# A change to a kernel

A Trainium2 kernel in Tile for eight cores. Each change is traced through the code before it is run; then its result is given, and at the end why.

## The inputs

From the reference program:

~~~python
D_MODEL = 2048
BATCH = 1
SEQ = 256
DEPTH = 1
HEAD_DIM = 64
ATTN_WIDTH = D_MODEL // 2
N_Q_HEADS = ATTN_WIDTH // HEAD_DIM
N_KV_HEADS = N_Q_HEADS // 4
GQA_GROUP = N_Q_HEADS // N_KV_HEADS
N_BRANCH = 3
CMP_LEN = 32
CMP_STRIDE = 16
CMP_OVERLAP = CMP_LEN // CMP_STRIDE
SLC_LEN = 64
SLC_TOPK = 16
WINDOW = 512
Q_BLOCK = 64
CONV_CHANNELS = D_MODEL - ATTN_WIDTH
CONV_TAPS = 31
D_MIX = ATTN_WIDTH + CONV_CHANNELS
D_FF = ((8 * D_MODEL // 3 + 255) // 256) * 256
FFN_CONV_TAPS = 3
N_BUCKETS = 32
MAX_DISTANCE = 128
NORM_EPS = 1e-6
NEG_INF = -1e30
Q_COLS = ATTN_WIDTH
KV_COLS = N_BRANCH * 2 * N_KV_HEADS * HEAD_DIM
GATE_COLS = N_BRANCH * N_Q_HEADS
CONV_IN_COLS = 2 * CONV_CHANNELS
IN_COLS = Q_COLS + KV_COLS + GATE_COLS + CONV_IN_COLS
kernel_name = "hymba_nsa_conformer_convffn"
_drawn_inputs = setup_float32
def setup_float32(seed: int = 0) -> dict:
    key = jax.random.key(0)
    ks = jax.random.split(key, 18)
    f32 = jnp.float32
    nrm = lambda k, shape, s: jax.random.normal(k, shape, f32) * s
    return {
        "x": nrm(ks[0], (BATCH, SEQ, D_MODEL), 1.0),
        "rel_bias": nrm(ks[1], (N_BUCKETS, N_Q_HEADS), 0.5),
        "mix_norm_g": 1.0 + nrm(ks[2], (DEPTH, D_MODEL), 0.02),
        "w_in": nrm(ks[3], (DEPTH, D_MODEL, IN_COLS), D_MODEL ** -0.5),
        "cmp_pos": nrm(ks[4], (DEPTH, 2, CMP_LEN, HEAD_DIM), 0.1),
        "cmp_w1": nrm(ks[5], (DEPTH, 2, CMP_LEN * HEAD_DIM, HEAD_DIM), (CMP_LEN * HEAD_DIM) ** -0.5),
        "cmp_w2": nrm(ks[6], (DEPTH, 2, HEAD_DIM, HEAD_DIM), HEAD_DIM ** -0.5),
        "conv_w": nrm(ks[7], (DEPTH, CONV_TAPS, CONV_CHANNELS), CONV_TAPS ** -0.5),
        "conv_b": nrm(ks[8], (DEPTH, CONV_CHANNELS), 0.01),
        "conv_ln_g": 1.0 + nrm(ks[9], (DEPTH, CONV_CHANNELS), 0.02),
        "conv_ln_b": nrm(ks[10], (DEPTH, CONV_CHANNELS), 0.01),
        "w_out": nrm(ks[11], (DEPTH, D_MIX, D_MODEL), D_MIX ** -0.5),
        "ffn_norm_g": 1.0 + nrm(ks[12], (DEPTH, D_MODEL), 0.02),
        "w_up": nrm(ks[13], (DEPTH, D_MODEL, 2 * D_FF), D_MODEL ** -0.5),
        "ffn_conv_w": nrm(ks[14], (DEPTH, FFN_CONV_TAPS, 2 * D_FF), FFN_CONV_TAPS ** -0.5),
        "ffn_conv_b": nrm(ks[15], (DEPTH, 2 * D_FF), 0.01),
        "w_down": nrm(ks[16], (DEPTH, D_FF, D_MODEL), D_FF ** -0.5),
        "final_norm_g": 1.0 + nrm(ks[17], (D_MODEL,), 0.02),
    }
def setup_float32(seed=0):
    import zlib
    import numpy as np
    out = dict(_drawn_inputs(seed))
    spreads = {}
    factors = {'mix_norm_g': 5.15,
     'conv_b': 19.758,
     'conv_ln_g': 18.777,
     'conv_ln_b': 38.337,
     'ffn_norm_g': 4.195,
     'ffn_conv_b': 21.42,
     'final_norm_g': 22.551,
     'cmp_pos': 3.05}
    for name, (base, spread) in spreads.items():
        noise = np.random.default_rng([zlib.crc32(name.encode()), seed]).standard_normal(out[name].shape)
        drawn = base * np.exp(spread * noise) if base else spread * noise
        out[name] = __import__('jax').numpy.asarray(drawn.astype(out[name].dtype))
    for name, factor in factors.items():
        out[name] = (out[name] * factor).astype(out[name].dtype)
    return out
def setup_inputs():
    return {k: jnp.asarray(v).astype(jnp.bfloat16) for k, v in setup_float32(0).items()}
~~~

## The kernel

This version passes the check below. Parts that the changes do not touch are left out, as marked.

~~~python
import math
import ml_dtypes
import numpy as np
import concourse.bass as bass
import concourse.tile as tile
from concourse import mybir
BF = mybir.dt.bfloat16
F32 = mybir.dt.float32
ALU = mybir.AluOpType
ACT = mybir.ActivationFunctionType
AX = mybir.AxisListType
GROUPS = [list(range(8))]
EPS = 1e-6
NEG = -1e30
D = 2048
KT = 16
QC = 128
KVC = 192
FFH = 704
NB = 32
def input_shard_spec():
    ax = ("core_a", "core_b", "hbm")
    return {
        "rel_bias": (None, ax),
        "conv_w": (None, None, ax),
        "conv_b": (None, ax),
        "conv_ln_g": (None, ax),
        "conv_ln_b": (None, ax),
    }
def _buckets(dist):
    n = np.maximum(dist, 0)
    nf = np.maximum(n, 1).astype(np.float32)
    half = NB // 2
    ratio = np.log(nf / np.float32(half)).astype(np.float32) / np.float32(math.log(128 / half))
    large = np.minimum(half + (ratio * np.float32(NB - half)).astype(np.int32), NB - 1)
    return np.where(n < half, n, large)
def _const_bf16():
    c = np.zeros((128, 640), np.float32)
    c[:, 0:128] = np.eye(128)
    c[:, 128:256] = np.eye(128)[::-1]
    dist = 255 - np.arange(384)
    buck = _buckets(dist)
    for m in range(384):
        if dist[m] >= 0:
            c[buck[m], 256 + m] = 1.0
        else:
            c[32, 256 + m] = 1.0
    return c.astype(ml_dtypes.bfloat16)
def _const_f32():
    c = np.zeros((128, 132), np.float32)
    grp = np.arange(128) // 8
    c[:, 0:128] = (grp[:, None] == grp[None, :]).astype(np.float32) / 2048.0
    c[:, 128] = (np.arange(128) >= 31).astype(np.float32)
    c[:, 129] = EPS * 256.0
    return c
def kernel(tc: tile.TileContext, ins: dict, outs: list) -> None:
    nc = tc.nc
    V, S, G, T, Y = nc.vector, nc.scalar, nc.gpsimd, nc.tensor, nc.sync
    cb_d = nc.inline_tensor(_const_bf16(), name="const_b")
    cf_d = nc.inline_tensor(_const_f32(), name="const_f")
    rscr = nc.dram_tensor("rscr", [2, 384], BF)
    x_d = ins["x"][0]
    win = ins["w_in"][0].rearrange("(k p) n -> p k n", p=128)
    wup_d = ins["w_up"][0].rearrange("(k p) n -> p k n", p=128)
    out_d = outs[0][0]
    E_ = mybir.EngineType
    ORDERED = {E_.PE, E_.DVE, E_.Activation, E_.Pool, E_.SP}
# ... lines 68 to 71 left out
    ):
        def st(name, shape, dt=BF, tag=None, bufs=1):
            if tag:
                return sb.tile(shape, dt, name=name, tag=tag, bufs=bufs)
            return sb.tile(shape, dt, name=name)
        turn = [0]
        def bank(shape, dt=F32, name="bank", at=None):
            if at is None:
                at = (turn[0] + 2) % 8
                turn[0] += 1
            return pp.tile(shape, dt, name=name, tag=f"bank{at}")
        def mm(out, lhsT, rhs, start, stop):
            return T.matmul(out, lhsT=lhsT, rhs=rhs, start=start, stop=stop, skip_group_check=True)
        def gate_on(load, inst):
            tc.add_manual_dep(load.ins, inst.ins.name,
                              mybir.DependencyInfo(mybir.DependencyClass.Sync, mybir.DependencyReason.DATA),
                              reason="leave the DMA engines to the exchange")
        ident = st("ident", [128, 128])
        anti_t = st("anti", [128, 128])
        onehot_t = st("onehot", [33, 384])
        cf = st("cf", [128, 4], F32)
        anti = anti_t[:]
        onehot = onehot_t[:]
        valid0 = cf[:, 0:1]
        kvm = st("kvm", [128, 2, 8, 64])
        kva = st("kva", [128, 2, 8, 64])
        stm = [st(f"stm{t}", [128, 6], F32) for t in range(2)]
        sta = [st(f"sta{t}", [128, 8, 6], F32) for t in range(2)]
        mixA = [st(f"mixA{t}", [128, 128]) for t in range(2)]
        mixB = [st(f"mixB{t}", [128, 128]) for t in range(2)]
        gA = [st(f"gA{t}", [128, 8, 128]) for t in range(2)]
        gB = [st(f"gB{t}", [128, 8, 128]) for t in range(2)]
        h2m = [st(f"h2m_{j}", [128, 2, 128]) for j in range(2)]
# ... lines 105 to 109 left out
        fw = (130, 64, 67)
        fo = [st(f"fo_{j}", [128, w], F32) for j, w in enumerate(fw)]
        fa0 = st("fa_0", [128, 8, 130], F32)
        fa1 = st("fa_1", [128, 8, 131], F32)
        fa = [fa0[:], fa1[:, :, 0:64], fa1[:, :, 64:131]]
        coll = tc.collective(
            replica_groups=GROUPS,
            shared_outs=[kva[:], sta[0][:], sta[1][:], gA[0][:], gA[1][:], gB[0][:], gB[1][:], h2a[:], ssa1[:]]
            + [a[0:64] if i == 5 else a[:] for i, a in enumerate(acta)] + fa,
            sems=22,
        )
        with coll as cc, tc.manual_schedule(engines=ORDERED):
            xt = [st(f"x_{t}", [128, D], tag="xo", bufs=2) for t in range(2)]
            Y.dma_start(out=xt[0][:], in_=x_d[0:128, :])
            Y.dma_start(out=ident[:], in_=cb_d[:, 0:128])
            gmr = st("gmr", [16, 128])
            Y.dma_start(out=gmr[:], in_=ins["mix_norm_g"][0].rearrange("(k p) -> k p", p=128))
            Y.dma_start(out=onehot, in_=cb_d[0:33, 256:640])
            Y.dma_start(out=xt[1][:], in_=x_d[128:256, :])
            pid = Y.partition_id()
            gpid = G.partition_id()
            kind = (pid + 7) // 8 + (pid + 6) // 8 + (pid // 4) * 2 - (pid + 2) // 8 + ((pid + 1) // 8) * 2
            wkv = st("wkv", [128, KT, 256], tag="wo")
            for i in range(4):
                Y.dma_start(out=wkv[:, 4 * i:4 * i + 4, :],
                            in_=win[:, 4 * i:4 * i + 4, bass.ds(kind * 256 + 1024, 256)])
            Y.dma_start(out=anti, in_=cb_d[:, 128:256])
            Y.dma_start(out=cf[:], in_=cf_d[:, 128:132])
            wq = st("wq", [128, KT, QC], tag="wq")
            for i in range(4):
                Y.dma_start(out=wq[:, 4 * i:4 * i + 4, :],
                            in_=win[:, 4 * i:4 * i + 4, bass.ds(pid * QC, QC)])
            wcv = st("wcv", [128, KT, 256], tag="wA")
            wcv_loads = []
            wg = st("wg", [128, KT, 6])
            for i, hh in ((0, 0), (0, 1), (1, 1), (2, 1), (3, 1), (1, 0), (2, 0), (3, 0), (-1, 0)):
                if i < 0:
                    wcv_loads.append(Y.dma_start(out=wg[:], in_=win[:, :, bass.ds(pid * 6 + 2560, 6)]))
                else:
                    wcv_loads.append(
                        Y.dma_start(out=wcv[:, 4 * i:4 * i + 4, 128 * hh:128 * hh + 128],
                                    in_=win[:, 4 * i:4 * i + 4, bass.ds(pid * 128 + (2608 + 1024 * hh), 128)]))
            w1 = st("w1", [128, 32, 128], tag="wB")
            w2k = st("w2k", [128, 128])
            w2v = st("w2v", [128, 64])
            relx = st("relx", [33, 2])
            ssx = st("ssx", [128, 2, 2], F32)
            mh = st("mh", [128, 2], F32)
            qz = st("qz", [128, 2, 256])
            hs = st("hs", [128, 384])
            pc = st("pc", [128, 2, 128])
            up = st("up", [128, 30 + 256])
            sc = st("sc", [128, 2, 2, 15], F32)
            ones = st("ones", [128, 128])
            warm = st("warm", [128, 1], F32)
            V.memset(ones[:], 1.0)
            V.memset(warm[:], 0.0)
            S.activation(out=warm[:], in_=warm[:], func=ACT.Exp)
            V.memset(relx[32:33, :], NEG)
            V.memset(ssx[:], 0.0)
            V.memset(mh[:], -0.5)
            for i in range(2):
                Y.dma_start(out=w1[64 * i:64 * i + 64, :, 64 * i:64 * i + 64],
                            in_=ins["cmp_w1"][0, i].rearrange("(l d) e -> d l e", d=64))
            wo = st("wo", [128, KT, 256], tag="wo")
            wo_d = ins["w_out"][0].rearrange("(k p) n -> p k n", p=128)
            Y.dma_start(out=wo[:, 0:8, :], in_=wo_d[:, 0:8, bass.ds(pid * 256, 256)])
            xres = st("xres", [128, 2, 256])
            gffr = st("gffr", [2, 128])
            Y.dma_start(out=gffr[:], in_=ins["ffn_norm_g"][0, bass.ds(pid * 256, 256)].rearrange("(c p) -> c p", c=2))
            wol = Y.dma_start(out=wo[:, 8:16, :], in_=wo_d[:, 8:16, bass.ds(pid * 256, 256)])
            wpa = st("wpa", [128, KT, 2, 256])
            wpb = st("wpb", [128, KT, 2, 448])
            wup_loads = []
            for k in range(0, KT, 4):
                for hh in (1, 0):
                    wup_loads.append(
                        Y.dma_start(out=wpa[:, k:k + 4, hh, :],
                                    in_=wup_d[:, k:k + 4, bass.ds(pid * FFH + 5632 * hh, 256)]))
            for k in range(0, KT, 2):
                for hh in (1, 0):
                    wup_loads.append(
                        Y.dma_start(out=wpb[:, k:k + 2, hh, :],
                                    in_=wup_d[:, k:k + 2, bass.ds(pid * FFH + 5632 * hh + 256, 448)]))
            gfi = st("gfi", [128, 256])
            Y.dma_start(out=gfi[:], in_=ins["final_norm_g"][bass.ds(pid * 256, 256)].unsqueeze(0).to_broadcast([128, 256]))
            cvr = st("cvr", [34, 128])
            posr = st("posr", [32, 2, 64])
# ... lines 198 to 206 left out
            rsx = st("rsx", [128, 2], F32)
            rsh = st("rsh", [128, 2], F32)
            xj = st("xj", [128, D], tag="xno")
            xj2 = st("xj2", [128, D], tag="xno")
            xT = st("xT", [128, KT, 256], tag="xT")
            H = 960
            bw0 = bank([128, 4, 128])
            b0 = bank([128, 128], BF)
            xb = [[bank([128, 4, 128], BF) for _ in range(4)], [bank([128, 6, 128], BF) for _ in range(3)]]
            def xslot(t, k):
                return xb[0][k // 4][:, k % 4, :] if t == 0 else xb[1][k // 6][:, k % 6, :]
            def xpose(t):
                for k in range(KT):
                    T.transpose(xslot(t, k), xt[t][:, k * 128:(k + 1) * 128], ident[:])
            def evac(t):
                T_ = slice(t * 128, (t + 1) * 128)
                n = (4, 6)[t]
                for k in range(12, 16) if t == 0 else range(6):
                    S.activation(out=xT[:, k, T_], in_=xslot(t, k), func=ACT.Copy, scale=gmT[:, k:k + 1])
                for b in range(3) if t == 0 else (1, 2):
                    k0, k1 = n * b, min(n * b + n, 16)
                    V.tensor_tensor(out=xT[:, k0:k1, T_], in0=xb[t][b][:, 0:k1 - k0, :],
                                    in1=gmT[:, k0:k1].unsqueeze(2).to_broadcast([128, k1 - k0, 128]), op=ALU.mult)
            for _ in range(7):
                mm(bw0[:], ones[:], ones[:].unsqueeze(1).to_broadcast([128, 4, 128]), True, True)
            S.activation(out=xj[:], in_=xt[0][:], func=ACT.Square, accum_out=ssx[:, 0, 0:1])
            T.transpose(b0[:, 0:16], gmr[:], ident[0:16, 0:16])
            V.tensor_copy(gmT[:], b0[:, 0:16])
            ssm = st("ssm", [128, 2], F32)
            def rs_x(t):
                C = slice(t, t + 1)
                if t:
                    V.tensor_tensor(out=ssx[:, 1, 0:1], in0=ssx[:, 1, 0:1], in1=ssx[:, 1, 1:2], op=ALU.add)
                V.tensor_scalar(out=ssm[:, C], in0=ssx[:, t, 0:1], scalar1=1.0 / D, scalar2=EPS, op0=ALU.mult,
                                op1=ALU.add)
                G.tensor_tensor(out=rsx[:, C], in0=ssm[:, C], in1=mh[:, C], op=ALU.pow)
            xpose(0)
# ... lines 244 to 263 left out
            def kv0(k0, k1):
                for k in range(k0, k1):
                    mm(bkv0[:], xT[:, k, 0:128], wkv[:, k, :], k == 0, k == KT - 1)
            def kv1(n0, n1):
                for n in range(n0, n1):
                    k = seq1[n]
                    for e in range(2):
                        mm(bkv1[e][:], xT[:, k, 128:256], wkv[:, k, 128 * e:128 * e + 128], n == 0, n == KT - 1)
# ... lines 272 to 280 left out
            dgr = st("dgr", [128, 2, 2, 128])
            def split_diag(dst, scale):
                for t in range(2):
                    V.tensor_scalar(out=dst[:, 0, t, :], in0=ident[:], scalar1=scale[:, t:t + 1], scalar2=None, op0=ALU.mult)
                    V.scalar_tensor_tensor(out=dst[:, 1, t, :], in0=ident[:], scalar=scale[:, t:t + 1], in1=dst[:, 0, t, :],
                                           op0=ALU.mult, op1=ALU.subtract)
            def rows(dst, src):
                for i in range(2):
                    mm(dst, ones[:], src[:, i].rearrange("p t f -> p (t f)"), i == 0, i == 1)
# ... lines 290 to 299 left out
            def twice(ap, n):
                return ap.rearrange("p (h f) -> p h f", f=64).unsqueeze(2).to_broadcast([128, n, 2, 64])
# ... lines 302 to 310 left out
            inc = cc.remote_dma_broadcast_einops(kva[:], kvm[:], remote_sem=cc.sems[0],
                                                 rearrange="R p t S f -> S p t R f")
            cc.wait_inc(cc.sems[0], inc, acquire=[kva[:]])
            G.memset(w2k[:], 0.0)
            G.memset(w2v[:], 0.0)
            G.memset(up[:, 0:30], 0.0)
            G.tensor_scalar(out=rsh[:], in0=rsx[:], scalar1=0.5, scalar2=None, op0=ALU.mult)
            G.dma_start(out=w2k[0:64, 0:64], in_=ins["cmp_w2"][0, 0])
            G.dma_start(out=w2k[0:64, 64:128], in_=ins["cmp_w2"][0, 0])
            G.dma_start(out=w2v[64:128, :], in_=ins["cmp_w2"][0, 1])
            for hh in range(2):
                G.dma_start(out=fcr[0:3, hh * FFH:(hh + 1) * FFH],
                            in_=ins["ffn_conv_w"][0, :, bass.ds(gpid * FFH + 5632 * hh, FFH)])
                G.dma_start(out=fcr[3:4, hh * FFH:(hh + 1) * FFH],
                            in_=ins["ffn_conv_b"][:, bass.ds(gpid * FFH + 5632 * hh, FFH)])
            dg = st("dg", [128, 32, 128], tag="wC")
            def diag(eng, k0, k1):
                for k in range(k0, k1):
                    src = cvh if k < 31 else cvT
                    if eng is S:
                        S.activation(out=dg[:, k, :], in_=ident[:], func=ACT.Copy, scale=src[:, k:k + 1])
                    else:
                        eng.tensor_scalar(out=dg[:, k, :], in0=ident[:], scalar1=src[:, k:k + 1], scalar2=None,
                                        op0=ALU.mult)
            diag(S, 0, 4)
# ... lines 336 to 338 left out
            for t in range(2):
                G.tensor_copy(xres[:, t, :], xt[t][:, bass.ds(gpid * 256, 256)])
            def conv_mm(hh, k0, k1):
                for k in range(k0, k1):
                    mm(bcv[hh][:], wcv[:, k, hh * 128:(hh + 1) * 128], xT[:, k, :], k == 0, k == KT - 1)
            def value_mm(t, k0, k1):
                for k in range(k0, k1):
                    mm(bval[t][:], wcv[:, k, 0:128], xT[:, k, t * 128:(t + 1) * 128], k == 0, k == KT - 1)
            thg = st("thg", [128, 256])
            gr = st("gr", [128, 256], F32)
# ... lines 349 to 353 left out
            brb = bank([128, 256])
            bk = bank([128, 3, 256], BF)
            bval = [bank([128, 128])]
            bcv = [None, bank([128, 256])]
            for k in range(KT):
                mm(bq[:], wq[:, k, :], xT[:, k, :], k == 0, k == KT - 1)
            rows(brb[:], dgr)
            rb = st("rb", [128, 256], F32)
            S.copy(out=rb[:], in_=brb[:])
            for h in range(2):
                V.scalar_tensor_tensor(out=qz[64 * h:64 * h + 64, h, :], in0=bq[64 * h:64 * h + 64, :], scalar=0.125,
                                       in1=rb[64 * h:64 * h + 64, :], op0=ALU.mult, op1=ALU.mult)
            diag(V, 21, 25)
            bs0 = bank([128, 2, 2, 128])
            bs1 = [bank([128, 2, 256]) for _ in range(2)]
            for h in range(2):
                for i in range(2):
                    mm(bs0[:, h, i, :], anti, rr[:, h, 128:256], h == 0 and i == 0, False)
            for h in range(2):
                for i in range(2):
                    mm(bs1[h][:, i, :], anti, rr[:, h, :], i == 0, False)
            for i in (1, 2, 0):
                for t in range(2):
                    T.transpose(bk[:, i, t * 128:(t + 1) * 128], kva[:, t, 2 * i:2 * i + 2, :].rearrange("p a b -> p (a b)"),
                                ident[:])
            S.copy(out=kT[:], in_=bk[:, 1:3, :])
            S.copy(out=tokT[:], in_=bk[:, 0, :])
            diag(S, 4, 10)
            value_mm(0, 0, 4)
            conv_mm(1, 0, 6)
            misc = bank([128, 512])
            bg = misc[:, 0:12].rearrange("p (t c) -> p t c", t=2)
            bh = misc[:, 16:31]
            bkc = misc[:, 64:256].rearrange("p (a c) -> p a c", a=3)
            bsc = misc[:, 256:320].rearrange("p (t h c) -> p t h c", t=2, h=2)
            for h in range(2):
                mm(bs0[:, h], qz[:, h, 0:128], kT[:, :, 0:128], False, True)
            for h in range(2):
                mm(bs1[h][:], qz[:, h, 128:256], kT[:], False, True)
            conv_mm(1, 6, 16)
            value_mm(0, 4, 12)
            bval.append(bank([128, 128], at=2))
            value_mm(1, 0, 12)
            value_mm(0, 12, 16)
            value_mm(1, 12, 16)
            for t in range(2):
                for k in range(KT):
                    mm(bg[:, t, :], xT[:, k, t * 128:(t + 1) * 128], wg[:, k, :], t == 0 and k == 0, k == KT - 1)
            bcn = [bank([128, 128]) for _ in range(2)]
            def taps(t, k0=0, k1=32):
                for k in range(k0, k1):
                    src = up[:, t * 128 + k:t * 128 + k + 128] if k < 31 else ones[:]
                    mm(bcn[t][:], src, dg[:, k, :], k == 0, k == 31)
            def stats(t):
                i_ = V.bn_stats(out=stm[t][:], in_=bcn[t][:])
                sem = cc.sems[(1, 10)[t]]
                inc = cc.remote_dma_broadcast_einops(sta[t][:], stm[t][:], remote_sem=sem, repeat="R p f -> S p R f")
                cc.wait_inc(sem, inc, acquire=[sta[t][:]])
                return i_
            mv = st("mv", [128, 2, 2], F32)
            rsp = st("rsp", [128, 2], F32)
            rsc = st("rsc", [128, 2], F32)
            z = st("z", [128, 2, 128])
            yh = st("yh", [128, 256], F32)
            ty = st("ty", [128, 256], F32)
            def ln_stats(t):
                V.bn_aggr(out=mv[:, t, :], in_=sta[t][:])
                i_ = V.tensor_scalar(out=rsc[:, t:t + 1], in0=mv[:, t, 1:2], scalar1=EPS, scalar2=None, op0=ALU.add)
                G.tensor_tensor(out=rsp[:, t:t + 1], in0=rsc[:, t:t + 1], in1=mh[:, t:t + 1], op=ALU.pow)
                return i_
            def ln_z(t):
                V.tensor_scalar(out=z[:, t, :], in0=bcn[t][:], scalar1=mv[:, t, 0:1], scalar2=rsp[:, t:t + 1],
                                op0=ALU.subtract, op1=ALU.mult)
            def ln_T(t):
                b = [bank([128, 128], BF, at=a) for a in ((0, 1), (2, 7))[t]]
                for a in b:
                    T.transpose(a[:], z[:, t, :], ident[:])
                return b
            nm = st("nm", [128, 2, 2, 2], F32)
            nmc = st("nmc", [128, 2, 2], F32)
            sm = st("sm", [128, 2, 2, 2], F32)
            smc = st("smc", [128, 2, 2], F32)
            p1 = st("p1", [128, 2, 2, 256])
            p0 = st("p0", [128, 2, 2, 128])
            gate = st("gate", [128, 2, 2, 3], F32)
            V.tensor_reduce(out=nm[:, 0], in_=bs0[:], axis=AX.X, op=ALU.max, negate=True)
            for h in range(2):
                V.tensor_reduce(out=nm[:, 1, h], in_=bs1[h][:], axis=AX.X, op=ALU.max, negate=True)
            def exps(t, h):
                for i in range(2):
                    src = bs1[h][:, i, :] if t else bs0[:, h, i, :]
                    dst = p1[:, h, i, :] if t else p0[:, h, i, :]
                    S.activation(out=dst, in_=src, func=ACT.Exp, bias=nm[:, t, h, i:i + 1],
                                 accum_out=sm[:, t, h, i:i + 1])
            th = st("th", [128, 15], F32)
            gv = gate[:].rearrange("p t h b -> p t (h b)")
            cfs = st("cfs", [128, 2, 2, 2], F32)
            cfc = st("cfc", [128, 2, 2], F32)
            ec = st("ec", [128, 2, 2, 15], F32)
            kcT = st("kcT", [128, 15])
            vc = st("vc", [128, 2, 64])
            def scale_p(t, eng, hs_=(0, 1)):
                if 0 in hs_:
                    V.reciprocal(cfs[:, t], sm[:, t])
                    V.tensor_tensor(out=cfs[:, t], in0=cfs[:, t], in1=gate[:, t, :, 1:3], op=ALU.mult)
                for h in hs_:
                    for i in range(2):
                        dst = p1[:, h, i, :] if t else p0[:, h, i, :]
                        eng.tensor_scalar(out=dst, in0=dst, scalar1=cfs[:, t, h, i:i + 1], scalar2=None, op0=ALU.mult)
            exps(0, 0)
            exps(0, 1)
            TS = (slice(0, 128), slice(128, 256))
            for t in TS:
                V.tensor_tensor(out=gr[:, t], in0=bcv[1][:, t], in1=rb[:, t], op=ALU.mult)
                S.activation(out=thg[:, t], in_=gr[:, t], func=ACT.Tanh, scale=0.5)
            for i in range(2):
                V.tensor_tensor(out=tp[:, i], in0=tokT[:, 16 * i:16 * i + 240].rearrange("p (n l) -> p n l", l=16),
                                in1=posT[:, 16 * i:16 * i + 16].unsqueeze(1).to_broadcast([128, 15, 16]), op=ALU.add)
            diag(V, 29, 32)
            exps(1, 0)
            for t in TS:
                V.tensor_tensor(out=ar[:, t], in0=bval[t.start // 128][:], in1=rb[:, t], op=ALU.mult)
                V.scalar_tensor_tensor(out=up[:, 30 + t.start:30 + t.stop], in0=thg[:, t], scalar=1.0, in1=ar[:, t],
                                       op0=ALU.add, op1=ALU.mult)
            for t in range(2):
                S.activation(out=gv[:, t, :], in_=bg[:, t, :], func=ACT.Tanh, scale=rsh[:, t:t + 1])
            taps(0)
            for l in range(32):
                mm(bh, w1[:, l, :], tp[:, l // 16, :, l % 16], l == 0, l == 31)
            exps(1, 1)
            V.tensor_scalar(out=gv, in0=gv, scalar1=0.5, scalar2=0.5, op0=ALU.mult, op1=ALU.add)
            V.tensor_scalar(out=gate[:, 0, :, 0], in0=gate[:, 0, :, 0], scalar1=valid0, scalar2=None, op0=ALU.mult)
            scale_p(0, V)
            scale_p(1, V, (0,))
            bo = [bank([128, 128]) for _ in range(2)]
            btc = bank([128, 6, 128], BF)
            pt0 = st("pt0", [128, 4, 128])
            pct = st("pct", [128, 2, 128])
            pt1 = [st(f"pt1_{h}", [128, 2, 2, 128]) for h in range(2)]
            for h in range(2):
                for i in range(2):
                    T.transpose(btc[:, 2 * h + i, :], p0[:, h, i, :], ident[:])
            S.activation(out=th[:], in_=bh, func=ACT.Tanh, scale=0.5)
            early = V.scalar_tensor_tensor(out=hs[:].rearrange("p (a b) -> p a b", b=192)[:, :, 0:15],
                                   in0=th[:].unsqueeze(1).to_broadcast([128, 2, 15]), scalar=1.0,
                                   in1=bh.unsqueeze(1).to_broadcast([128, 2, 15]), op0=ALU.add, op1=ALU.mult)
            scale_p(1, V, (1,))
            for ld in wup_loads[0:4]:
                gate_on(ld, early)
            stats(0)
            fcv = fcr[:].rearrange("p (h f) -> p h f", h=2)
            fcl = st("fcl", [4, 128])
            V.tensor_copy(fcl[:].rearrange("p (h f) -> p h f", h=2), fcv[:, :, 640:704])
            mm(bkc[:, 0, 0:15], w2k[:], hs[:, 0:15], True, True)
            for i in range(2):
                mm(bkc[:, 1 + i, :], hs[:, 128 * i:128 * i + 128], w2v[:], False, True)
            S.mul(kcT[:], bkc[:, 0, 0:15], 0.5)
            S.mul(vc[:], bkc[:, 1:3, :], 0.5)
            S.copy(out=pt0[:], in_=btc[:, 0:4, :])
            bp = []
            def p1_T(h):
                b = bank([128, 2, 2, 128], BF)
                for i in range(2):
                    for s in range(2):
                        T.transpose(b[:, i, s, :], p1[:, h, i, s * 128:(s + 1) * 128], ident[:])
                bp.append(b)
                S.copy(out=pt1[h][:], in_=b[:])
            taps(1, 0, 6)
            for h in range(2):
                for t, (o, n) in enumerate(((159, 7), (31, 15))):
                    mm(bsc[:, t, h, 0:n], anti, rr[:, h, o::16], h == 0 and t == 0, False)
                    mm(bsc[:, t, h, 0:n], qz[:, h, t * 128:(t + 1) * 128], kcT[:, 0:n], False, True)
            for t, n in ((0, 7), (1, 15)):
                V.tensor_reduce(out=nmc[:, t, :], in_=bsc[:, t, :, 0:n], axis=AX.X, op=ALU.max, negate=True)
            for t, n in ((0, 7), (1, 15)):
                V.tensor_tensor(out=sc[:, t, :, 0:n], in0=bsc[:, t, :, 0:n],
                                in1=nmc[:, t].unsqueeze(2).to_broadcast([128, 2, n]), op=ALU.add)
            S.activation(out=ec[:], in_=sc[:], func=ACT.Exp)
            p1_T(0)
            p1_T(1)
            ln_stats(0)
            V.tensor_reduce(out=smc[:], in_=ec[:], axis=AX.X, op=ALU.add)
            V.reciprocal(cfc[:], smc[:])
            V.tensor_tensor(out=cfc[:], in0=cfc[:], in1=gate[:, :, :, 0], op=ALU.mult)
            V.tensor_tensor(out=pc[:].rearrange("p t (h n) -> p t h n", n=64)[:, :, :, 0:15], in0=ec[:],
                            in1=cfc[:].unsqueeze(3).to_broadcast([128, 2, 2, 15]), op=ALU.mult)
            taps(1, 6, 27)
            for t in range(2):
                T.transpose(btc[:, 4 + t, :], pc[:, t, :], ident[:])
            taps(1, 27, 32)
            ln_z(0)
            V.tensor_copy(pct[:], btc[:, 4:6, :])
            stats(1)
            bz0 = ln_T(0)
            def ln_out(t, b):
                w = slice(t * 128, (t + 1) * 128)
                S.activation(out=ty[:, w], in_=b[0][:], func=ACT.Tanh, scale=cvh[:, 32:33], bias=cvh[:, 33:34])
                V.tensor_scalar(out=yh[:, w], in0=b[1][:], scalar1=cvh[:, 32:33], scalar2=cvh[:, 33:34],
                                op0=ALU.mult, op1=ALU.add)
                i_ = V.scalar_tensor_tensor(out=mixB[t][:], in0=ty[:, w], scalar=1.0, in1=yh[:, w], op0=ALU.add,
                                       op1=ALU.mult)
                inc = cc.remote_dma_broadcast_einops(gB[t][:], mixB[t][:], remote_sem=cc.sems[3 + t],
                                                     repeat="R p f -> S p R f")
                cc.wait_inc(cc.sems[3 + t], inc, acquire=[gB[t][:]])
                return i_
            def send_mix(dst, src, sem):
                inc = cc.remote_dma_broadcast_einops(dst[:], src[:], remote_sem=sem, repeat="R p f -> S p R f")
                cc.wait_inc(sem, inc, acquire=[dst[:]])
            for h in range(2):
                for i in range(2):
                    mm(bo[0][64 * h:64 * h + 64, :], kva[:, 0, 6 + i, :], pt0[:, 2 * h + i, :], i == 0, False)
                mm(bo[0][64 * h:64 * h + 64, :], vc[:, h, :], pct[:, 0, :], False, True)
            for h in range(2):
                for i in range(2):
                    for s in range(2):
                        mm(bo[1][64 * h:64 * h + 64, :], kva[:, s, 6 + i, :], pt1[h][:, i, s, :], i == 0 and s == 0, False)
                mm(bo[1][64 * h:64 * h + 64, :], vc[:, h, :], pct[:, 1, :], False, True)
            S.copy(out=mixA[0][:], in_=bo[0][:])
            send_mix(gA[0], mixA[0], cc.sems[2])
            bwarm = bank([128, 512], at=5)
            def spin(n):
                for _ in range(n):
                    mm(bwarm[:], ident[:], wo[:, 0:2, :], True, True)
            fT = st("fT", [128, 11, 4], F32)
            bf = bank([128, 11, 4], BF, at=6)
            for i in range(5):
                for hh in range(2):
                    T.transpose(bf[:, 2 * i + hh, :], fcr[:, hh * FFH + i * 128:hh * FFH + i * 128 + 128],
                                ident[0:4, 0:4])
            T.transpose(bf[:, 10, :], fcl[:], ident[0:4, 0:4])
            gfT = st("gfT", [128, 2], F32)
            bmisc = bank([128, 64], BF, at=7)
            T.transpose(bmisc[:, 0:2], gffr[:], ident[0:2, 0:2])
            ln_out(0, bz0)
            spin(3)
            S.copy(out=mixA[1][:], in_=bo[1][:])
            send_mix(gA[1], mixA[1], cc.sems[16])
            gates = ln_stats(1)
            for ld in wup_loads[4:5]:
                gate_on(ld, gates)
            V.tensor_copy(fT[:], bf[:])
            V.tensor_copy(gfT[:], bmisc[:, 0:2])
            ln_z(1)
            bx = [[bank([128, 128], at=3 + 2 * j + c) for c in range(2)] for j in range(2)]
            x1T = st("x1T", [128, 2, 256])
            sq = st("sq", [128, 2, 256])
            def w_out(j, k0, last, cs=(0, 1)):
                for c in cs:
                    C = slice(c * 128, (c + 1) * 128)
                    for r in range(8):
                        rhs = gA[j][:, r, :] if k0 == 0 else gB[j][:, r, :]
                        mm(bx[j][c][:], wo[:, k0 + r, C], rhs, False, last and r == 7)
            for j in range(2):
                for c in range(2):
                    mm(bx[j][c][:], xres[:, j, c * 128:c * 128 + 128], ident[:], True, False)
            w_out(0, 0, False, (0,))
            def send_h0(c):
                if c == 0:
                    i_ = V.tensor_scalar(out=h2m[0][:, 0, :], in0=bx[0][0][:], scalar1=gfT[:, 0:1], scalar2=None,
                                         op0=ALU.mult)
                else:
                    i_ = S.activation(out=h2m[0][:, 1, :], in_=bx[0][1][:], func=ACT.Copy, scale=gfT[:, 1:2])
                sem = cc.sems[(5, 17)[c]]
                inc = cc.remote_dma_broadcast_einops(h2a[:, 0, :, 128 * c:128 * c + 128], h2m[0][:, c, :], remote_sem=sem,
                                                     repeat="R p f -> S p R f")
                cc.wait_inc(sem, inc, acquire=[h2a[:, 0, :, 128 * c:128 * c + 128]])
                return i_
            def send_h(j):
                V.tensor_scalar(out=h2m[j][:, 0, :], in0=bx[j][0][:], scalar1=gfT[:, 0:1], scalar2=None, op0=ALU.mult)
                i_ = S.activation(out=h2m[j][:, 1, :], in_=bx[j][1][:], func=ACT.Copy, scale=gfT[:, 1:2])
                inc = cc.remote_dma_broadcast_einops(h2a[:, j], h2m[j][:].rearrange("p c a -> p (c a)"),
                                                     remote_sem=cc.sems[5 + j], repeat="R p f -> S p R f")
                cc.wait_inc(cc.sems[5 + j], inc, acquire=[h2a[:, j]])
                return i_
            def keep(j):
                J = slice(j * 128, (j + 1) * 128)
                for c in range(2):
                    S.activation(out=sq[:, c, J], in_=bx[j][c][:], func=ACT.Square)
                    V.tensor_copy(x1T[:, c, J], bx[j][c][:])
            ln_out(1, ln_T(1))
            w_out(0, 0, False, (1,))
            w_out(0, 8, True, (0,))
            send_h0(0)
            w_out(0, 8, True, (1,))
            sent0 = send_h0(1)
            for ld in wup_loads[5:7]:
                gate_on(ld, sent0)
            w_out(1, 0, False)
            w_out(1, 8, True)
            keep(0)
# ... lines 644 to 652 left out
            def rms1():
                V.tensor_reduce(out=ms1[:], in_=ssa1[:].rearrange("p r j -> p j r"), axis=AX.X, op=ALU.add)
                G.tensor_tensor(out=rs1[:], in0=ms1[:], in1=mh[:], op=ALU.pow)
                split_diag(dg2, rs1)
                rows(brb2[:], dg2)
                S.mul(rb2[:], brb2[:], float(D) ** 0.5)
            order = [0, 1, 2, 5, 3, 4]
            wmx = st("wmx", [128, KT, 128], tag="wq")
            def wmx_copy(k):
                for hh in range(2):
                    V.tensor_copy(wmx[:, k:k + 4, 64 * hh:64 * hh + 64],
                                  wpb[:, k:k + 4, hh, 384:448])
# ... lines 665 to 678 left out
            uo = {}
            def up_mm(i, hh, k, j=None):
                if i < 2:
                    w = wpa[:, k, hh, i * 128:(i + 1) * 128]
                elif i < 5:
                    w = wpb[:, k, hh, (i - 2) * 128:(i - 1) * 128]
                else:
                    w = wmx[:, k, :]
                o = uo[(i, hh)]
                r = h2v[:, k]
                if j is not None:
                    o, r = o[:, j * 128:(j + 1) * 128], h2v[:, k, j]
                mm(o, w, r, k == 0 and j != 1, k == KT - 1)
            def sums():
                for j in range(2):
                    for c in range(2):
                        mm(bss[:, j:j + 1], sq[:, c, j * 128:(j + 1) * 128], ones[:, 0:1], j == 0 and c == 0, c == 1)
                sent1 = V.tensor_scalar(out=ssm1[:], in0=bss[:], scalar1=EPS * D / 8, scalar2=None, op0=ALU.add)
                inc = cc.remote_dma_broadcast_einops(ssa1[:], ssm1[:], remote_sem=cc.sems[7], repeat="R p f -> S p R f")
                cc.wait_inc(cc.sems[7], inc, acquire=[ssa1[:]])
                for ld in wup_loads[7:]:
                    gate_on(ld, sent1)
# ... lines 701 to 712 left out
            def send_act(i):
                dst = acta[5][0:64] if i == 5 else acta[i][:]
                inc = cc.remote_dma_broadcast_einops(dst, act[i][:], remote_sem=cc.sems[8 + i],
                                                     repeat="R p f -> S p R f")
                cc.wait_inc(cc.sems[8 + i], inc, acquire=[dst])
            steps = []
            for i in order:
# ... lines 720 to 723 left out
            def pieces(n):
                i, hh = steps[n]
                return i, hh, scr[:, n % 4, :], scr[:, 4 + n % 4, :], 10 if i == 5 else 2 * i + hh, sgs[order.index(i) % 2]
            def f_u(n):
                i, hh, u, c, fi, sg = pieces(n)
                if i < 5 and (hh == 0 or i in (1, 2, 4)) and n < nst - 1:
                    S.copy(out=urs[n % 3][:], in_=uo[(i, hh)])
                    G.tensor_tensor(out=u, in0=urs[n % 3][:], in1=rb2[:], op=ALU.mult)
                else:
                    V.tensor_tensor(out=u, in0=uo[(i, hh)], in1=rb2[:], op=ALU.mult)
            def f_i(n):
                i, hh, u, c, fi, sg = pieces(n)
                S.activation(out=c, in_=u, func=ACT.Identity, scale=fT[:, fi, 2:3], bias=fT[:, fi, 3:4])
            def f_t(n):
                i, hh, u, c, fi, sg = pieces(n)
                for q in (1, 2):
                    V.scalar_tensor_tensor(out=c[:, q:], in0=u[:, 0:256 - q], scalar=fT[:, fi, 2 - q:3 - q], in1=c[:, q:],
                                           op0=ALU.mult, op1=ALU.add)
# ... lines 742 to 754 left out
            def stage(n, a, b):
                if n < min(b, 4):
                    f_u(n)
                if a <= n - 1 < b:
                    f_i(n - 1)
                if a <= n - 2:
                    f_t(n - 2)
                    f_p(n - 2)
                if 4 <= n < b:
                    f_u(n)
# ... lines 765 to 771 left out
            KA = 7
# ... lines 773 to 791 left out
            CW = (slice(0, 256), slice(0, 128), slice(128, 256))
            def down(q, i):
                J = slice(0, 128) if q == 0 else slice(128, 256)
                C = CW[q]
                if i == order[0]:
                    for c in range(2) if q == 0 else (q - 1,):
                        o = bd[0][:, c * 128:(c + 1) * 128] if q == 0 else bd[q][:]
                        mm(o, x1T[:, c, J], ident[:], c == 0 or q > 0, False)
                for r in range(8 if i < 5 else 4):
                    mm(bd[q][:], acta[i][:, r if i < 5 else 2 * r, J], wd[i][:, r, C], False, i == order[-1] and r == 7)
            def send_fo(q):
                n = 128 if q == 0 else 64
                a = fo[q][:, 128:129] if q == 0 else fo[2][:, 63 + q:64 + q]
                S.activation(out=junk[:, 0:2 * n], in_=bd[q][:], func=ACT.Square, accum_out=a)
                V.scalar_tensor_tensor(out=fo[q][:, 0:n].bitcast(BF), in0=bd[q][:], scalar=float(D) ** 0.5, in1=gfi[:, CW[q]],
                                       op0=ALU.mult, op1=ALU.mult)
                sem = cc.sems[(14, 15, 18)[q]]
                inc = cc.remote_dma_broadcast_einops(fa[q], fo[q][:], remote_sem=sem, repeat="R p f -> S p R f")
                cc.wait_inc(sem, inc, acquire=[fa[q]])
            def store(j):
                J = slice(j, j + 1)
                src = (fa0, fa1)[j][:, :, 128:130 + j]
                V.tensor_reduce(out=ms2[:, J], in_=src, axis=AX.XY, op=ALU.add)
                G.tensor_tensor(out=rs2[:, J], in0=ms2[:, J], in1=mh[:, J], op=ALU.pow)
                y = st(f"y_{j}", [128, 8, 256], tag="xo", bufs=2)
                for e in range(2):
                    E = slice(4 * e, 4 * e + 4)
                    V.tensor_scalar(out=y[:, E, :], in0=(fa0, fa1)[j][:, E, 0:128].bitcast(BF), scalar1=rs2[:, J],
                                    scalar2=None, op0=ALU.mult)
                    (S if e else Y).dma_start(out=out_d[j * 128:(j + 1) * 128, 1024 * e:1024 * e + 1024],
                                              in_=y[:, E].rearrange("p r f -> p (r f)"))
# ... lines 823 to 834 left out
~~~

## The check

Each version is built for the chip and then run in the instruction-level simulator with its race detector on. The run must end, and the outputs must be finite and agree with the reference within bounds. A version can fail by a data race, a semaphore race, a deadlock, NaN or inf, wrong values, a read of memory that it has not written, or a refusal by the build. The simulator fills memory that was never written with NaN and refuses most reads of bytes that still belong to an earlier tile. Tile gives a tile its slot at its first write; tiles of one tag take their slots in the order in which the code first writes them, while other ready work may be reordered; a deadlock over slots is found when the kernel is built. The race detector takes semaphore waits and drains, with what follows from them, as order. Queue order serves between TensorE's matmuls and transposes, except in the row-tile case below; on another engine it does not order a compute instruction's write after an earlier compute instruction's read, whatever the distance. It also counts as data races, when nothing orders them, two engines on one PSUM bank and 32-partition quadrant, reads included; two matmuls from different row tiles of one tiling mode into one bank and quadrant; and two Pool instructions in which different Q7 cores both read or both write the same 16 partitions, the cores being counted from each operand's start partition. A wait on an engine's compute instruction covers its earlier compute instructions. Most reads of SBUF or PSUM bytes last written under another tensor's name are refused, padding included.

## Change 1, to the kernel above

~~~diff
--- before.py
+++ after.py
@@ -142,10 +142,7 @@
             wcv = st("wcv", [128, KT, 256], tag="wA")
             wcv_loads = []
             wg = st("wg", [128, KT, 6])
-            for i, hh in ((0, 0), (0, 1), (1, 1), (2, 1), (3, 1), (1, 0), (2, 0), (3, 0), (-1, 0)):
-                if i < 0:
-                    wcv_loads.append(Y.dma_start(out=wg[:], in_=win[:, :, bass.ds(pid * 6 + 2560, 6)]))
-                else:
+            for i, hh in ((0, 0), (0, 1), (1, 1), (2, 1), (3, 1), (1, 0), (2, 0), (3, 0)):
                     wcv_loads.append(
                         Y.dma_start(out=wcv[:, 4 * i:4 * i + 4, 128 * hh:128 * hh + 128],
                                     in_=win[:, 4 * i:4 * i + 4, bass.ds(pid * 128 + (2608 + 1024 * hh), 128)]))
@@ -171,6 +168,7 @@
             for i in range(2):
                 Y.dma_start(out=w1[64 * i:64 * i + 64, :, 64 * i:64 * i + 64],
                             in_=ins["cmp_w1"][0, i].rearrange("(l d) e -> d l e", d=64))
+            Y.dma_start(out=wg[:], in_=win[:, :, bass.ds(pid * 6 + 2560, 6)])
             wo = st("wo", [128, KT, 256], tag="wo")
             wo_d = ins["w_out"][0].rearrange("(k p) n -> p k n", p=128)
             Y.dma_start(out=wo[:, 0:8, :], in_=wo_d[:, 0:8, bass.ds(pid * 256, 256)])
@@ -382,7 +380,7 @@
             value_mm(0, 0, 4)
             conv_mm(1, 0, 6)
             misc = bank([128, 512])
-            bg = misc[:, 0:12].rearrange("p (t c) -> p t c", t=2)
+            bg = bank([128, 2, 6], at=4)
             bh = misc[:, 16:31]
             bkc = misc[:, 64:256].rearrange("p (a c) -> p a c", a=3)
             bsc = misc[:, 256:320].rearrange("p (t h c) -> p t h c", t=2, h=2)
@@ -396,9 +394,6 @@
             value_mm(1, 0, 12)
             value_mm(0, 12, 16)
             value_mm(1, 12, 16)
-            for t in range(2):
-                for k in range(KT):
-                    mm(bg[:, t, :], xT[:, k, t * 128:(t + 1) * 128], wg[:, k, :], t == 0 and k == 0, k == KT - 1)
             bcn = [bank([128, 128]) for _ in range(2)]
             def taps(t, k0=0, k1=32):
                 for k in range(k0, k1):
@@ -475,74 +470,86 @@
                 V.tensor_tensor(out=ar[:, t], in0=bval[t.start // 128][:], in1=rb[:, t], op=ALU.mult)
                 V.scalar_tensor_tensor(out=up[:, 30 + t.start:30 + t.stop], in0=thg[:, t], scalar=1.0, in1=ar[:, t],
                                        op0=ALU.add, op1=ALU.mult)
-            for t in range(2):
-                S.activation(out=gv[:, t, :], in_=bg[:, t, :], func=ACT.Tanh, scale=rsh[:, t:t + 1])
-            taps(0)
+            exps(1, 1)
+            taps(0, 0, 27)
             for l in range(32):
                 mm(bh, w1[:, l, :], tp[:, l // 16, :, l % 16], l == 0, l == 31)
-            exps(1, 1)
-            V.tensor_scalar(out=gv, in0=gv, scalar1=0.5, scalar2=0.5, op0=ALU.mult, op1=ALU.add)
-            V.tensor_scalar(out=gate[:, 0, :, 0], in0=gate[:, 0, :, 0], scalar1=valid0, scalar2=None, op0=ALU.mult)
-            scale_p(0, V)
-            scale_p(1, V, (0,))
-            bo = [bank([128, 128]) for _ in range(2)]
-            btc = bank([128, 6, 128], BF)
-            pt0 = st("pt0", [128, 4, 128])
-            pct = st("pct", [128, 2, 128])
-            pt1 = [st(f"pt1_{h}", [128, 2, 2, 128]) for h in range(2)]
-            for h in range(2):
-                for i in range(2):
-                    T.transpose(btc[:, 2 * h + i, :], p0[:, h, i, :], ident[:])
+            taps(0, 27, 32)
             S.activation(out=th[:], in_=bh, func=ACT.Tanh, scale=0.5)
             early = V.scalar_tensor_tensor(out=hs[:].rearrange("p (a b) -> p a b", b=192)[:, :, 0:15],
-                                   in0=th[:].unsqueeze(1).to_broadcast([128, 2, 15]), scalar=1.0,
-                                   in1=bh.unsqueeze(1).to_broadcast([128, 2, 15]), op0=ALU.add, op1=ALU.mult)
-            scale_p(1, V, (1,))
+                                           in0=th[:].unsqueeze(1).to_broadcast([128, 2, 15]), scalar=1.0,
+                                           in1=bh.unsqueeze(1).to_broadcast([128, 2, 15]), op0=ALU.add, op1=ALU.mult)
             for ld in wup_loads[0:4]:
                 gate_on(ld, early)
             stats(0)
             fcv = fcr[:].rearrange("p (h f) -> p h f", h=2)
             fcl = st("fcl", [4, 128])
             V.tensor_copy(fcl[:].rearrange("p (h f) -> p h f", h=2), fcv[:, :, 640:704])
+            V.reciprocal(cfs[:], sm[:])
+            taps(1, 0, 3)
             mm(bkc[:, 0, 0:15], w2k[:], hs[:, 0:15], True, True)
             for i in range(2):
                 mm(bkc[:, 1 + i, :], hs[:, 128 * i:128 * i + 128], w2v[:], False, True)
             S.mul(kcT[:], bkc[:, 0, 0:15], 0.5)
             S.mul(vc[:], bkc[:, 1:3, :], 0.5)
-            S.copy(out=pt0[:], in_=btc[:, 0:4, :])
-            bp = []
-            def p1_T(h):
-                b = bank([128, 2, 2, 128], BF)
-                for i in range(2):
-                    for s in range(2):
-                        T.transpose(b[:, i, s, :], p1[:, h, i, s * 128:(s + 1) * 128], ident[:])
-                bp.append(b)
-                S.copy(out=pt1[h][:], in_=b[:])
-            taps(1, 0, 6)
+            for t in range(2):
+                for k in range(KT):
+                    mm(bg[:, t, :], xT[:, k, t * 128:(t + 1) * 128], wg[:, k, :], t == 0 and k == 0, k == KT - 1)
+            for t in range(2):
+                S.activation(out=gv[:, t, :], in_=bg[:, t, :], func=ACT.Tanh, scale=rsh[:, t:t + 1])
             for h in range(2):
                 for t, (o, n) in enumerate(((159, 7), (31, 15))):
                     mm(bsc[:, t, h, 0:n], anti, rr[:, h, o::16], h == 0 and t == 0, False)
                     mm(bsc[:, t, h, 0:n], qz[:, h, t * 128:(t + 1) * 128], kcT[:, 0:n], False, True)
+            V.tensor_scalar(out=gv, in0=gv, scalar1=0.5, scalar2=0.5, op0=ALU.mult, op1=ALU.add)
+            V.tensor_scalar(out=gate[:, 0, :, 0], in0=gate[:, 0, :, 0], scalar1=valid0, scalar2=None, op0=ALU.mult)
+            V.tensor_tensor(out=cfs[:], in0=cfs[:], in1=gate[:, :, :, 1:3], op=ALU.mult)
             for t, n in ((0, 7), (1, 15)):
                 V.tensor_reduce(out=nmc[:, t, :], in_=bsc[:, t, :, 0:n], axis=AX.X, op=ALU.max, negate=True)
             for t, n in ((0, 7), (1, 15)):
                 V.tensor_tensor(out=sc[:, t, :, 0:n], in0=bsc[:, t, :, 0:n],
                                 in1=nmc[:, t].unsqueeze(2).to_broadcast([128, 2, n]), op=ALU.add)
             S.activation(out=ec[:], in_=sc[:], func=ACT.Exp)
-            p1_T(0)
-            p1_T(1)
-            ln_stats(0)
+            for h in range(2):
+                for i in range(2):
+                    S.activation(out=p0[:, h, i, :], in_=p0[:, h, i, :], func=ACT.Copy, scale=cfs[:, 0, h, i:i + 1])
+            def scale_p1(h):
+                for i in range(2):
+                    V.tensor_scalar(out=p1[:, h, i, :], in0=p1[:, h, i, :], scalar1=cfs[:, 1, h, i:i + 1], scalar2=None,
+                                    op0=ALU.mult)
+            scale_p1(0)
             V.tensor_reduce(out=smc[:], in_=ec[:], axis=AX.X, op=ALU.add)
             V.reciprocal(cfc[:], smc[:])
             V.tensor_tensor(out=cfc[:], in0=cfc[:], in1=gate[:, :, :, 0], op=ALU.mult)
             V.tensor_tensor(out=pc[:].rearrange("p t (h n) -> p t h n", n=64)[:, :, :, 0:15], in0=ec[:],
                             in1=cfc[:].unsqueeze(3).to_broadcast([128, 2, 2, 15]), op=ALU.mult)
-            taps(1, 6, 27)
+            scale_p1(1)
+            bo = [bank([128, 128]) for _ in range(2)]
+            btc = bank([128, 6, 128], BF)
+            pt0 = st("pt0", [128, 4, 128])
+            pct = st("pct", [128, 2, 128])
+            pt1 = [st(f"pt1_{h}", [128, 2, 2, 128]) for h in range(2)]
+            bp = []
+            def p1_T(h):
+                b = bank([128, 2, 2, 128], BF)
+                for i in range(2):
+                    for s in range(2):
+                        T.transpose(b[:, i, s, :], p1[:, h, i, s * 128:(s + 1) * 128], ident[:])
+                bp.append(b)
+            taps(1, 3, 23)
+            p1_T(0)
+            for h in range(2):
+                for i in range(2):
+                    T.transpose(btc[:, 2 * h + i, :], p0[:, h, i, :], ident[:])
             for t in range(2):
                 T.transpose(btc[:, 4 + t, :], pc[:, t, :], ident[:])
-            taps(1, 27, 32)
+            S.copy(out=pt0[:], in_=btc[:, 0:4, :])
+            V.tensor_copy(pct[:], btc[:, 4:6, :])
+            S.copy(out=pt1[0][:], in_=bp[0][:])
+            p1_T(1)
+            taps(1, 23, 32)
+            ln_stats(0)
             ln_z(0)
-            V.tensor_copy(pct[:], btc[:, 4:6, :])
             stats(1)
             bz0 = ln_T(0)
             def ln_out(t, b):
@@ -569,6 +576,7 @@
                         mm(bo[1][64 * h:64 * h + 64, :], kva[:, s, 6 + i, :], pt1[h][:, i, s, :], i == 0 and s == 0, False)
                 mm(bo[1][64 * h:64 * h + 64, :], vc[:, h, :], pct[:, 1, :], False, True)
             S.copy(out=mixA[0][:], in_=bo[0][:])
+            S.copy(out=pt1[1][:], in_=bp[1][:])
             send_mix(gA[0], mixA[0], cc.sems[2])
             bwarm = bank([128, 512], at=5)
             def spin(n):
~~~

### Trace

**Step 1. Hunks in order.**
- `wg` load: moved out of the `wcv_loads` loop to the Y queue after the two `w1` loads. `wcv_loads` now has 8 entries.
- `bg`: becomes its own tile, `bank([128, 2, 6], at=4)`, tag `bank4`, instead of `misc[:, 0:12]`.
- `bg` matmuls: moved from before `bcn` to after the `bkc` matmuls.
- Large hunk: `exps(1, 1)` earlier; `taps` split 0–27 and 27–32, then 0–3, 3–23, 23–32; one `cfs` reciprocal and one product; `p0` scaled on ScalarE; `p1` scaled by `scale_p1`; `bo`, `btc`, `pt0`, `pct`, `pt1` created later; `p1_T` loses its `S.copy`; `ln_stats(0)` later.
- Last hunk: `S.copy(out=pt1[1][:], in_=bp[1][:])` added after the copy to `mixA[0]`.

**Step 2. The `wg` load.** Does it still land before its reader? The writer is `Y.dma_start(out=wg[:], ...)`, before the `wo` load; the reader is the `bg` matmul, later in the code, so Tile records that dependency. The loop body is one deeper-indented statement, which is legal Python. Left-out lines may use `wcv_loads`; that use is not printed.

**Step 3. The bank of `bg`.** What else uses tag `bank4`? Left-out `bank` calls hide the absolute turn. Call `brb`'s bank r; then `bk` is r+1, `bval[0]` r+2, `bcv[1]` r+3, `bs0` r+4, `bs1` r+5 and r+6, `misc` r+7, `bcn` r and r+1, `bo` r+2 and r+3, `btc` r+4, `p1_T` r+5 and r+6. The fixed choices (`bval` at 2, `bwarm` at 5, `bf` at 6, `bmisc` at 7) fit r=1, an inference. Around `bg`, bank 4 then holds `bcv[1]`, `bg`, `bo[1]`. `bcv[1]` is last read by the `gr` product, before the new `bg` matmuls; `bg` is last read by the two Tanh activations, before `bo[1]` is written. The first-write order agrees with the code order. An explicit `at` does not advance `turn`, so later banks are unchanged.

**Step 4. Accumulation bits.** For `bg`, `t == 0 and k == 0` starts and clears the bank's bits; t=1, k=0 finds clear bits on columns 6–11 and overwrites, as the Trainium skill's PSUM page states; k=1 to 15 add. In `misc`, `bh` starts at l=0 and ends at l=31; `bkc[:, 0]` starts next and clears bits, so `bkc[:, 1:3]` overwrites; then `bsc` h=0, t=0 starts, and the other three blocks overwrite and add. `taps` lies in another bank, so its splits leave its bits alone. The sums are intact.

**Step 5. The gates and `cfs`.** Is `sm` complete at `V.reciprocal(cfs[:], sm[:])`? All four `exps` calls precede it. `gate[:, :, :, 1:3]` has steps 6, 3, 1, and the first two merge into 4 by 3, so the operand is [128, 4, 2]. `gv` is written by Tanh from `bg`, then mapped to 0.5x+0.5, then multiplied by `valid0` for branch 0, before `cfs` uses branches 1 and 2 and `cfc` uses branch 0. The values match the former `scale_p` arithmetic.

**Step 6. Scaling `p0` and `p1`.** `S.activation(out=p0[:, h, i, :], in_=p0[:, h, i, :], func=ACT.Copy, scale=cfs[:, 0, h, i:i + 1])` is a per-partition pointer scale, a form that ACTIVATE takes. It follows the `cfs` product by data dependency. `scale_p1(0)` and `scale_p1(1)` cover h=0 and 1, i=0 and 1, once each.

**Step 7. Cycles between engines.** ScalarE: `th` needs `bh`; `kcT` needs `bkc`; Tanh needs `bg`; `ec` needs `sc`; the `p0` copies need `cfs`. VectorE: `early` needs `th`; `gv` needs Tanh; `sc` needs `bsc`. TensorE: `bkc` needs `hs`; `bg` needs no later result; `bsc` needs `kcT`. Each wait points to an earlier item in the code, so there is no cycle so far. `stats(0)` still goes out before `stats(1)`, on semaphores 1 and 10.

**Step 8. `btc`.** All six transposes now precede `S.copy(out=pt0[:], ...)` and `V.tensor_copy(pct[:], ...)`, two engines reading one bank with no data dependency between them. Tile's bank tracking serializes two engines on one bank of one tensor, so this pair is ordered.

**Step 9. Who writes `pt1`?** Formerly `p1_T(h)` ended with `S.copy(out=pt1[h][:], in_=b[:])`. Now the two copies are separate. `S.copy(out=pt1[0][:], in_=bp[0][:])` stands after the `btc` reads, before any `bo` matmul. For h=1 the only writer is `S.copy(out=pt1[1][:], in_=bp[1][:])`. Where does it stand against its readers?

The readers are `mm(bo[1][64 * h:64 * h + 64, :], kva[:, s, 6 + i, :], pt1[h][:, i, s, :], ...)`. At h=0 the four matmuls read `pt1[0]`, already written. At h=1 they read `pt1[1][:, 0, 0, :]`, then `[0, 1]`, `[1, 0]`, `[1, 1]`. This loop is context before `S.copy(out=mixA[0][:], in_=bo[0][:])`, and the new copy comes after that line. So in code order all four reads of `pt1[1]` precede its only write.

Could Tile turn the edge round? It tracks accesses as they are traced: the read finds no earlier write, so no read-after-write edge exists, and the later copy becomes a write-after-read that waits for the matmuls. `pt1[1]` has its own name, `pt1_1`, and no memset. Its slot comes with a first write that has not happened when the matmuls are traced, so they read bytes not written under that name.

**Step 10. Remaining places.** `p1_T(1)` appends `bp[1]` in bank 7 (r=1), read by the late copy before `bmisc` at 7. `ln_stats(0)`, `ln_z(0)`, `stats(1)` and `ln_T(0)` keep their relative order; `ln_T(0)` at banks 0 and 1 follows the last reads of `misc` and `bcn[0]`.

**Step 11. Weighing.** The bank move, gates and `btc` reads close. The read of `pt1[1]` before its only write does not depend on a schedule: it holds on every core and run. It should surface as a read of unwritten memory. A build that stops at a tile read before it has a slot is the lesser possibility, and NaN downstream would be only a consequence. The forecast is failure by a read of never-written memory at the `bo[1]` matmuls for h=1.

Verdict before the run: it reads memory that it has not written, or goes out of bounds (chance of passing: 3 in 100).

### Result

The version read memory that it had not written, or went out of bounds.

~~~text
concourse.bass_interp.WorkerFailure: Worker process crashed during simulation: 3 (exit code 1), 4 (exit code 1), 5 (exit code 1), 6 (exit code 1), 8 (exit code 1)
Worker 3 raised RuntimeError: Attempt to read data for sbuf tensor pt1_1_750 (id: 119) accessed memory that's uninitialized
(The other workers' errors are in this exception's `raised`, and on stderr.)
~~~

## Trying a fix

Step 9 already found this fault. `pt1_1_750` in worker 3's message is the tile `pt1_1`, that is `pt1[1]`, which the `bo[1]` matmuls for h=1 read. The other workers' errors are not printed. The copy from `bp[1]` must precede those reads, and can still follow the `mixA[0]` copy.

~~~diff
--- before.py
+++ after.py
@@ -571,4 +571,6 @@
                     mm(bo[0][64 * h:64 * h + 64, :], kva[:, 0, 6 + i, :], pt0[:, 2 * h + i, :], i == 0, False)
                 mm(bo[0][64 * h:64 * h + 64, :], vc[:, h, :], pct[:, 0, :], False, True)
+            S.copy(out=mixA[0][:], in_=bo[0][:])
+            S.copy(out=pt1[1][:], in_=bp[1][:])
             for h in range(2):
                 for i in range(2):
@@ -576,6 +578,4 @@
                         mm(bo[1][64 * h:64 * h + 64, :], kva[:, s, 6 + i, :], pt1[h][:, i, s, :], i == 0 and s == 0, False)
                 mm(bo[1][64 * h:64 * h + 64, :], vc[:, h, :], pct[:, 1, :], False, True)
-            S.copy(out=mixA[0][:], in_=bo[0][:])
-            S.copy(out=pt1[1][:], in_=bp[1][:])
             send_mix(gA[0], mixA[0], cc.sems[2])
             bwarm = bank([128, 512], at=5)
~~~

Both ScalarE copies now stand between the `bo[0]` and `bo[1]` loops, so all of `pt1[1]` is written before its first read. `mixA[0]` needs only `bo[0]`, and `bp[1]` is complete, so no cycle arises. No tile or space is added. The remaining risk is a second fault of the large reordering, hidden by the stop, or a left-out use of `wcv_loads`; the printed banks and sums appear sound. Chance of passing: 87 in 100.

The patched version passed the check.

The run confirms that the version passes once both ScalarE copies stand between the two `bo` loops; it was not run on a chip. The patch cures the fault: the h=1 matmuls now wait for the copy that they need. It keeps the copy behind that of `mixA[0]` and adds no order beyond that. It gives up only issuing the two copies after the second loop.

## Why change 1 failed

The deciding rule is that Tile derives order from the accesses as the code issues them: a read traced before the only write gets no producer, and the write waits for the read. The order comes from the code; that unwritten memory is refused comes from the check. Before the change, `p1_T(h)` ended with `S.copy(out=pt1[h][:], in_=b[:])`, so both tiles were filled before the `bo` matmuls.

On a chip. It would be harmed (not run): by the code, those matmuls multiply leftover SBUF bytes into `bo[1]`, which goes out through `mixA[1]`.

The trace in hindsight. Step 9 decided it, and the patched version bears it out. The result settles the doubt left in step 11: the build did not stop, and the simulator refused the read. The message prints only worker 3's error and lists five workers, so "on every core" follows from the code rather than the output. Step 3 rested on an inference for r=1 because earlier `bank` calls are left out, and step 10's bank 7 leans on it. Step 2 left the unprinted uses of `wcv_loads` open. The patched version passed, so the check found no second fault behind the first.

To carry over. When a change takes a copy out of a helper and issues it separately for each tile, find for every tile the first reader in code order and check that its copy stands before it, since Tile orders a later write after the read.
